# A change to a kernel

A Trainium2 kernel in raw Bass. Each change is traced through the code before it is run; then its result is given, and at the end why.

## The inputs

From the reference program:

~~~python
D_MODEL = 1024
BATCH = 1
SEQ = 256
DEPTH = 1
CHUNK = 64
GMLP_BLOCK = 128
GMLP_GROUPS = 4
GMLP_WIDTH = D_MODEL
GMLP_GROUP_DIM = GMLP_WIDTH // GMLP_GROUPS
SB_HEADS = 16
SB_HEAD_DIM = 64
SB_WIDTH = SB_HEADS * SB_HEAD_DIM
SB_QBLOCK = 128
D_FF = 2816
N_BRANCHES = 2
D_IN = 2 * GMLP_WIDTH + 3 * SB_WIDTH + N_BRANCHES * D_MODEL
EPS = 1e-6
DEPTH_2 = 2
N_HEADS = 16
HEAD_DIM = D_MODEL // N_HEADS
D_FF_2 = 4 * D_MODEL
N_A_LAYERS = DEPTH_2 // 2
N_B_LAYERS = DEPTH_2 - N_A_LAYERS
MOBA_BLOCK = 256
MOBA_TOPK = 3
MOBA_Q_CHUNK = 16
FOX_Q_BLOCK = 128
RMS_EPS = 1e-6
NEG_INF = -1e30
_drawn_inputs = setup_inputs
def setup_inputs(seed=0):
    out = dict(first_inputs(seed))
    for name, value in second_inputs(seed + 1).items():
        if name != "x":
            out[name + "_2"] = value
    return out
def setup_inputs(seed=0):
    import zlib
    import numpy as np
    out = dict(_drawn_inputs(seed))
    spreads = {}
    factors = {'b_gate': 5.164,
     'gmlp_ln_g': 4.17,
     'gmlp_ln_b': 3.738,
     'ff2_norm': 2.975,
     'attn_norm_2': 8.0,
     'kv_norm_2': 8.0,
     'mlp_norm_2': 3.553,
     'final_norm_2': 2.854}
    for name, (base, spread) in spreads.items():
        noise = np.random.default_rng([zlib.crc32(name.encode()), seed]).standard_normal(out[name].shape)
        drawn = base * np.exp(spread * noise) if base else spread * noise
        out[name] = __import__('jax').numpy.asarray(drawn.astype(out[name].dtype))
    for name, factor in factors.items():
        out[name] = (out[name] * factor).astype(out[name].dtype)
    return out
~~~

## The kernel

This version passes the check below. Parts that the changes do not touch are left out, as marked.

~~~python
from contextlib import ExitStack
import numpy as np
import concourse.bass as bass
from concourse import mybir
from concourse.alu_op_type import AluOpType as ALU
ACT = mybir.ActivationFunctionType
F32 = mybir.dt.float32
F32R = mybir.dt.float32r
BF16 = mybir.dt.bfloat16
I32 = mybir.dt.int32
AX_X = mybir.AxisListType.X
ds = bass.ds
P = 128
D = 1024
KT = D // P
TOK = 2
S = TOK * P
HEADS = 16
DH = 64
PAIRS = HEADS // 2
# ... lines 21 to 26 left out
GD = D // GROUPS
CHUNK = 64
EPS = 1e-6
NEG = -1e30
FAR = 1e33
# ... lines 32 to 68 left out
    now, at = {}, {}
    for name, adds in PHASES:
        at[name] = dict(now)
# ... lines 72 to 77 left out
def at(phase, key):
    return AT[phase].get(key, 0)
# ... lines 80 to 100 left out
def two_blocks(nc, x_in, ff1_norm, ff1_w_gate, ff1_w_up, ff1_w_down, mix_norm, w_in, b_gate, gmlp_ln_g,
# ... lines 102 to 105 left out
    with ctx:
        def sb(name, shape, dt=F32, scope=ctx):
            return scope.enter_context(nc.sbuf_tensor(name, shape, dt))
        def sem(name):
            return ctx.enter_context(nc.semaphore(name))
# ... lines 111 to 131 left out
        nones = sb("nones", [P, P])
# ... lines 133 to 135 left out
        rbc = sb("rbc", [P, S])
# ... lines 137 to 149 left out
        gates = sb("gates", [P, TOK, 2 * D], scope=one)
        ln_rows = sb("ln_rows", [P, 2, D], scope=one)
        wst = sb("wst", [P, GROUPS, P], scope=one)
        bn6 = sb("bn6", [P, TOK * GROUPS, 6], scope=one)
        bn2 = sb("bn2", [P, TOK * GROUPS, 2], scope=one)
        ln_rstd = sb("ln_rstd", [P, TOK * GROUPS], scope=one)
        one.close()
        two = ctx.enter_context(ExitStack())
        xq_hi = sb("xq_hi", [P, KT, S], F32R, scope=two)
        xq_lo = sb("xq_lo", [P, KT, S], F32R, scope=two)
        dist = sb("dist", [P, 3 * P], scope=two)
        mask = sb("mask", [P, 3 * P], scope=two)
        nslope = sb("nslope", [P, HEADS], scope=two)
        bias = sb("bias", [P, 2, 2, 3 * P], scope=two)
        dist_i = bias[:, 0, 0, :].bitcast(I32)
        wf = sb("wf", [P, KT, HEADS], scope=two)
        wf_hi = sb("wf_hi", [P, KT, HEADS], F32R, scope=two)
        wf_lo = sb("wf_lo", [P, KT, HEADS], F32R, scope=two)
        bf = sb("bf", [P, HEADS], scope=two)
        fz = sb("fz", [P, TOK, HEADS], scope=two)
        fe = sb("fe", [P, TOK, HEADS], scope=two)
# ... lines 171 to 177 stand in the diff
        landed = [sem(f"landed{n}") for n in range(RAW)]
        s = {name: sem(name) for name in (
            "hi_ready", "lo_ready", "used",
            "x_in", "rows_in", "gain_in", "gain_ready", "gain_cols", "gain_prod", "gain_in2", "blk1_in", "ws_ready", "wst_done",
            "ws_in", "pool_turns", "sp_turns", "const_done", "const2_done", "gate_in", "wf_in", "row2_in", "zero_done",
            "ms_done", "rms_done", "rstd_done", "rprod_done", "half_done", "diag_done", "rbc_ready", "rbc_done", "vall_done", "tr_ready", "tr_hi", "tr_lo",
            "up_done", "g_done", "nrm_done", "act_done", "h_done", "ht_hi", "ht_lo", "x_done", "rsq_done",
            "qt_done", "kt_done", "v_done", "z_ready", "r_ready",
            "abs_done", "exp_done", "ln_done", "sp_done", "spm_done", "w_done", "wm_done",
            "y_ready", "y_hi", "y_lo", "bias_done", "sm_done", "p_done", "rs_done", "pn_done",
# ... lines 188 to 194 stand in the diff
        qkv_moba = [tiles(moba_w_qkv_2[0])[:, :, n * D:(n + 1) * D] for n in range(3)]
        kv = tiles(w_kv_2)
        qkv_fox = [tiles(fox_w_q_2[0]), kv[:, :, 0:D], kv[:, :, D:2 * D]]
        qkv_stick = [win[:, :, (2 + n) * D:(3 + n) * D] for n in range(3)]
        wo = [tiles(w_o_2[n]) for n in range(2)]
        def turn_banks(phase):
            return bank[0:2] if phase in ("turn_ff1", "turn_ff2", "turn_mlp0", "turn_mlp1") else t_bank
# ... lines 202 to 207 left out
        def _(sp):
# ... lines 209 to 214 left out
            def small_loads():
                rows = [mix_norm[0:1], ff2_norm[0:1], attn_norm_2[0:1], attn_norm_2[1:2],
# ... lines 217 to 306 left out
            for tok in range(TOK):
                sp.wait_ge(s["x_done"], at("final2", "x_done") + tok + 1)
                sp.dma_start(out[0, tok * P:(tok + 1) * P, :], x[:, tok, :]).then_inc(s["stored"], 16)
            sp.wait_ge(s["stored"], 16 * TOK)
        @block.gpsimd
        def _(pool):
            count = {"n": 0}
            def const(ins, name="const_done"):
                ins.then_inc(s[name], 1)
                count["n"] += 1
                pool.wait_ge(s[name], count["n"])
            pool.memset(eps[:], EPS).then_inc(s["zero_done"], 1)
            const(pool.memset(ident[:], 0.0))
            const(pool.affine_select(out=ident[:], in_=ident[:], compare_op=ALU.not_equal, fill=1.0, base=0,
                                     pattern=[[-1, P]], channel_multiplier=1))
            const(pool.memset(ones[:], 1.0))
            const(pool.memset(nones[:], -1.0))
            const(pool.affine_select(out=tri[:], in_=ones[:], compare_op=ALU.is_ge, fill=0.0, base=0,
                                     pattern=[[1, P]], channel_multiplier=-1))
            const(pool.affine_select(out=ntri[:], in_=nones[:], compare_op=ALU.is_ge, fill=0.0, base=0,
                                     pattern=[[-1, P]], channel_multiplier=1))
# ... lines 328 to 332 left out
            for tok in range(TOK):
                pool.dma_start(gates[:, tok, :], b_gate.broadcast_to([P, 2 * D])).then_inc(s["gate_in"], 16)
            pool.dma_start(row_gain[:], final_norm.rearrange("(a n) -> a n", a=1).broadcast_to([P, D]))\
                .then_inc(s["gain_in2"], 16)
            def causal(buf, h):
                v = buf[:, h, 0:512].rearrange("p (b t) -> p b t", b=2)[:, :, 0:P]
                return pool.affine_select(out=v, in_=v, compare_op=ALU.is_gt, fill=0.0, base=0,
                                          pattern=[[0, 2], [1, P]], channel_multiplier=-1)
            def biases(phase, pr):
                if pr >= 2:
                    pool.wait_ge(s["sm_done"], at(phase, "sm_done") + 2 * pr - 2)
                for h in range(2):
                    n, v = 2 * pr + h, bias[:, pr % 2, h, :]
                    if phase == "moba":
# ... lines 347 to 355 stand in the diff
                    pool.wait_ge(s["y_ready"], own + pr - 1)
                    pool.sem_inc(s["pool_turns"], 1)
                else:
                    pool.wait_ge(s["y_ready"], own)
                    pool.wait_ge(s["vall_done"], at(phase, "vall_done") + 4)
                pool.tensor_copy(vn[:, e, :, :], side[:, :, ds(pr * P, P)]).then_inc(s["v_done"], 1)
                if phase != "stick":
# ... lines 363 to 371 left out
            def pairs(phase):
                if phase == "fox":
                    pool.wait_ge(s["cn_done"], 1)
# ... lines 375 to 384 left out
            def normalized(phase, n):
                pool.wait_ge(s["rbc_done"], at(phase, "rbc_done") + 1)
                by_token = rbc[:].unsqueeze(1).broadcast_to([P, 2, S])
                for m in range(n):
                    for part in range(2):
                        pool.wait_ge(s["g_done"], at(phase, "g_done") + 4 * m + 2 * part + 2)
                        pool.tensor_tensor(work[1][:, part, :].rearrange("p (a b) -> p a b", a=2),
                                           work[0][:, part, :].rearrange("p (a b) -> p a b", a=2), by_token,
                                           ALU.mult).then_inc(s["nrm_done"], 1)
# ... lines 394 to 396 left out
            for tok in range(TOK):
                v = a_uv[:, tok, 0:D]
                pool.wait_ge(s["ln_done2"], GROUPS * (tok + 1))
                pool.tensor_tensor(v, v, ln_rows[:, 0, :], ALU.mult).then_inc(s["lng_done"], 1)
                pool.wait_ge(s["lng_done"], tok + 1)
                pool.tensor_tensor(v, v, ln_rows[:, 1, :], ALU.add).then_inc(s["v_ln"], 1)
            pool.wait_ge(s["x_done"], at("turn_ff2", "x_done"))
            count["n"] = 0
            for t, base in ((0, 0), (P, P)):
                const(pool.iota(dist_i[:, t:t + P + base], pattern=[[-1, P + base]], base=base,
                                channel_multiplier=1), "const2_done")
            const(pool.tensor_copy(dist[:], dist_i[:]), "const2_done")
            const(pool.memset(mask[:], 0.0), "const2_done")
            for t, base in ((0, 0), (P, P)):
                for buf, fill in ((dist, FAR), (mask, NEG)):
                    v = buf[:, t:t + P + base]
                    const(pool.affine_select(out=v, in_=v, compare_op=ALU.is_ge, fill=fill, base=base,
                                             pattern=[[-1, P + base]], channel_multiplier=1), "const2_done")
            for h in range(HEADS):
                const(pool.memset(nslope[:, h:h + 1], -float(np.float32(2.0 ** (-8.0 * (h + 1) / HEADS)))),
                      "const2_done")
            pool.dma_start(wf[:], tiles(w_f_2)).then_inc(s["wf_in"], 16)
            pool.dma_start(bf[:], b_f_2.rearrange("(a n) -> a n", a=1).broadcast_to([P, HEADS]))\
                .then_inc(s["wf_in"], 16)
            normalized("ff2", N_FF)
            pool.wait_ge(s["x_done"], at("stat_moba", "x_done"))
            pool.dma_start(row_gain[:], final_norm_2.rearrange("(a n) -> a n", a=1).broadcast_to([P, D]))\
# ... lines 424 to 430 stand in the diff
            act.dma_start(gain_rows[0:8, :], ff1_norm.rearrange("a (k p) -> (a k) p", p=P))\
                .then_inc(s["gain_in"], 16)
            for tok in range(TOK):
                act.dma_start(x[:, tok, :], x_in[0, tok * P:(tok + 1) * P, :]).then_inc(s["x_in"], 16)
            def hi(c, i=0):
                if c >= UNITS:
                    return
                w = UNIT[c][0]
                act.wait_ge(landed[c % RAW], landed_value(c, i))
                act.wait_ge(s["used"], c + 1 + RING * i)
                act.activation(w_hi[:, c % RING, 0:w], raw[:, c % RAW, 0:w], ACT.Copy).then_inc(s["hi_ready"], 1)
# ... lines 442 to 453 left out
            def turned(phase, half, sets):
                banks = turn_banks(phase)
                for b in range(2):
                    act.wait_ge(s["tr_ready"], at(phase, "tr_ready") + 2 * half + b + 1)
                    for k in range(4 * half + 2 * b, 4 * half + 2 * b + 2):
                        for dst, g in sets:
                            src = banks[b][:, (k % 2) * S:(k % 2 + 1) * S]
                            scale = 1.0 if g is None else gain[:, 8 * g + k:8 * g + k + 1]
                            act.activation(dst[:, k, :], src, ACT.Copy, scale=scale).then_inc(s["tr_hi"], 1)
            def ffn(phase, n, stats):
                b, gated = at(phase, "units"), phase in ("ff1", "ff2")
                parts = 1 if gated else 2
                def chunk(c, m, before=lambda: None):
# ... lines 467 to 471 left out
                    if gated:
                        if m == 0:
                            act.wait_ge(s["rbc_ready"], at(phase, "rbc_ready") + 1)
                            act.activation(rbc[:], bank[0][:, 0:S], ACT.Copy).then_inc(s["rbc_done"], 1)
# ... lines 476 to 481 left out
                    for t in range(parts):
                        act.wait_ge(s["h_done"], at(phase, "h_done") + parts * m + t + 1)
                        src = work[2][:, 1, :] if gated else work[1][:, t, :]
                        act.activation(flat(ht_hi[:, 2 * t:2 * t + 2, :]), src, ACT.Copy).then_inc(s["ht_hi"], 1)
# ... lines 486 to 490 left out
            def attention(phase, soft, turn_b, stats):
# ... lines 492 to 494 left out
                def values(e):
                    consumed(act, b + 4 * e + 3)
                    for tok in range(TOK):
                        act.activation(side[:, tok, e * 512:(e + 1) * 512], bank[2 * e + tok][:], ACT.Copy,
                                       scale=rstd[:, tok:tok + 1]).then_inc(s["vall_done"], 1)
                def first_part(pr, e):
                    for h in range(2):
                        if soft:
                            act.wait_ge(s["sm_done"], own + 2 * pr + h + 1)
                            for t, cols in ((0, slice(0, P)), (1, slice(P, 3 * P))):
                                ins = act.activation(work[1][:, h, cols], work[0][:, h, cols], ACT.Exp,
                                                     scale=-1.0, bias=mx[:, h, t:t + 1],
                                                     accum_out=rsum[:, h, t:t + 1])
                            ins.then_inc(s["p_done"], 1)
                        else:
                            act.wait_ge(s["z_ready"], hp + 2 * pr + h + 1)
                            act.activation(work[0][:, h, 0:3 * P], bank[4 + 2 * e + h][:, 0:3 * P], ACT.Abs)\
                                .then_inc(s["abs_done"], 1)
                    if not soft:
                        for h in range(2):
                            act.wait_ge(s["abs_done"], own + 2 * pr + h + 1)
                            act.activation(work[0][:, h, 0:3 * P], work[0][:, h, 0:3 * P], ACT.Exp, scale=-1.0)\
                                .then_inc(s["exp_done"], 1)
                        for h in range(2):
                            act.wait_ge(s["exp_done"], own + 2 * pr + h + 1)
                            act.activation(work[0][:, h, 0:3 * P], work[0][:, h, 0:3 * P], ACT.Ln, bias=1.0)\
                                .then_inc(s["ln_done"], 1)
                def second_part(pr, e):
                    for h in range(2):
                        act.wait_ge(s["r_ready"], hp + 2 * pr + h + 1)
                        src = t_bank[h] if soft else bank[4 + 2 * e + h]
                        act.activation(work[2][:, h, 0:3 * P], src[:, 0:3 * P], ACT.Copy if soft else ACT.Exp)\
                            .then_inc(s["w_done"], 1)
# ... lines 528 to 541 stand in the diff
                stats()
                act.wait_ge(s["rstd_done"], at(phase, "rstd_done"))
                act.preload_act_table_set("natural_log_exp_and_others")
                hi(b + 6)
                hi(b + 7)
# ... lines 547 to 559 stand in the diff
                    act.wait_ge(s["fabs_done"], 1)
# ... lines 561 to 573 stand in the diff
                b, n = at(phase, "units"), dict(PHASES)[phase]["units"] // RING
                def body(i):
                    for e in range(2):
                        for j in range(4):
                            hi(b + 4 * e + AHEAD + j, i)
# ... lines 579 to 677 left out
        def _(dve):
            def lo(c, i=0):
                if c >= UNITS:
                    return
                w = UNIT[c][0]
                dve.wait_ge(s["hi_ready"], c + 1 + RING * i)
                dve.tensor_tensor(w_lo[:, c % RING, 0:w], raw[:, c % RAW, 0:w],
                                  w_hi[:, c % RING, 0:w].bitcast(F32), ALU.subtract).then_inc(s["lo_ready"], 1)
# ... lines 686 to 710 left out
            def ffn(phase, n, stats):
                b, gated = at(phase, "units"), phase in ("ff1", "ff2")
                def chunk(c, m, before=lambda: None):
# ... lines 714 to 731 left out
                    else:
                        for t in range(2):
                            dve.wait_ge(s["g_done"], at(phase, "g_done") + 4 * m + 2 * t + 2)
                            dve.scalar_tensor_tensor(work[1][:, t, :], work[0][:, t, :], 0.0, work[0][:, t, :],
                                                     ALU.max, ALU.mult).then_inc(s["h_done"], 1)
# ... lines 737 to 749 left out
            def diagonal(phase):
                dve.wait_ge(s["rstd_done"], at(phase, "rstd_done"))
                for tok in range(TOK):
                    ins = dve.tensor_scalar(diag[:, tok, :], ident[:], rstd[:, tok:tok + 1], None, ALU.mult)
                ins.then_inc(s["diag_done"], 1)
            def squared_root(phase):
                root(phase)
                dve.wait_ge(s["rstd_done"], at(phase, "rstd_done") + 2)
                dve.tensor_tensor(rstd_sq[:], rstd[:], rstd[:], ALU.mult).then_inc(s["rsq_done"], 1)
# ... lines 759 to 770 left out
            def attention(phase, kind, turn_b, stats):
# ... lines 772 to 774 left out
                def q_evac(c, i, e):
                    consumed(dve, c + 1, i)
                    dve.scalar_tensor_tensor(qt[:, e, :], q_bank[:, 0:S], float(DH) ** -0.5, rbc[:],
                                             ALU.mult, ALU.mult).then_inc(s["qt_done"], 1)
                def k_evac(c, i, e):
                    consumed(dve, c + 3, i)
                    dve.tensor_tensor(kt[:, e, :], k_bank[:, 0:S], rbc[:], ALU.mult).then_inc(s["kt_done"], 1)
                def first_part(pr):
                    if kind == "stick":
                        return
                    for h in range(2):
                        dve.wait_ge(s["z_ready"], hp + 2 * pr + h + 1)
                        dve.wait_ge(s["bias_done"], at(phase, "bias_done") + 2 * pr + h + 1)
                        a, z, c = work[0][:, h, :], bank[4 + h], bias[:, pr % 2, h, :]
                        dve.tensor_tensor_reduce(a[:, 0:P], z[:, 0:P], c[:, 0:P], -1.0, FAR, ALU.add, ALU.min,
# ... lines 790 to 796 stand in the diff
                            dve.scalar_tensor_tensor(work[1][:, h, 0:3 * P], bank[4 + 2 * e + h][:, 0:3 * P], 0.0,
                                                     work[0][:, h, 0:3 * P], ALU.max, ALU.add)\
                                .then_inc(s["sp_done"], 1)
                        else:
                            dve.wait_ge(s["p_done"], own + 2 * pr + h + 1)
                            dve.reciprocal(rinv[:, h, :], rsum[:, h, :]).then_inc(s["rs_done"], 1)
                            dve.wait_ge(s["rs_done"], own + 2 * pr + h + 1)
                            for t, cols in ((0, slice(0, P)), (1, slice(P, 3 * P))):
                                v = work[1][:, h, cols]
                                ins = dve.tensor_scalar(v, v, rinv[:, h, t:t + 1], None, ALU.mult)
                            ins.then_inc(s["pn_done"], 1)
                def y_part(pr):
# ... lines 809 to 824 stand in the diff
                stats()
# ... lines 826 to 832 stand in the diff
                    for tok in range(TOK):
                        ins = dve.scalar_tensor_tensor(fz[:, tok, :], t_bank[0][:, tok * HEADS:(tok + 1) * HEADS],
                                                       rstd[:, tok:tok + 1], bf[:], ALU.mult, ALU.add)
                    ins.then_inc(s["fz_done"], 1)
# ... lines 837 to 861 stand in the diff
                def body(b, i, m0):
                    for e in range(2):
                        for j in range(4):
                            lo(b + 4 * e + AHEAD + j, i)
# ... lines 866 to 871 left out
            def gate_bias(m, e, c, i):
                for tok in range(TOK):
                    consumed(dve, c, i)
                    g = gates[:, tok, ds(m * 512, 512)]
                    dve.scalar_tensor_tensor(g, bank[2 * e + tok][:], rstd[:, tok:tok + 1], g,
                                             ALU.mult, ALU.add).then_inc(s["pj_done"], 1)
            def gated(phase, half):
                def evac(m, e, c, i):
                    for tok in range(TOK):
# ... lines 881 to 883 left out
                        if half:
                            dve.tensor_tensor(v, bank[2 * e + tok][:], g, ALU.mult).then_inc(s["pj_done"], 1)
                        else:
                            t = work[1][:, tok, :]
                            dve.tensor_tensor(t, bank[2 * e + tok][:], g, ALU.mult).then_inc(s["pj_done"], 1)
                            dve.wait_ge(s["pj_done"], at(phase, "pj_done") + 2 * m + tok + 1)
                            dve.tensor_tensor(v, v, t, ALU.add).then_inc(s["m_done"], 1)
# ... lines 891 to 904 left out
            dve.tensor_copy(gain[:, 0:8], bank[2][:, 0:8]).then_inc(s["gain_cols"], 1)
# ... lines 906 to 911 left out
            def first_stats():
# ... lines 913 to 915 left out
                dve.tensor_copy(gain[:, 8:76], bank[2][:, 8:76]).then_inc(s["gain_cols"], 1)
# ... lines 917 to 945 left out
            for n in range(TOK * GROUPS):
# ... lines 947 to 950 left out
                dve.scalar_tensor_tensor(u, bank[4 + 2 * tok + g // 2][:, (g % 2) * GD:(g % 2 + 1) * GD],
                                         gain[:, 64 + g:65 + g], u, ALU.add, ALU.mult).then_inc(s["ya_done"], 1)
# ... lines 953 to 993 left out
            def two_roots():
                dve.wait_ge(s["gain_in2"], 16)
                final("stat_final1")
                root("stat_moba")
                dve.wait_ge(s["rstd_done"], at("moba", "rstd_done"))
                dve.tensor_tensor(rstd[:], rstd[:], rstd_f[:], ALU.mult).then_inc(s["rprod_done"], 1)
            dve.wait_ge(s["const2_done"], 8 + HEADS)
            attention("moba", "moba", lambda: turned("turn_moba", 1, [(xt_lo, xt_hi, 10)]), two_roots)
            w_o("w_o0", lambda: turned("turn_mlp0", 0, [(xt_lo, xt_hi, 5)]))
            turned("turn_mlp0", 1, [(xt_lo, xt_hi, 5)])
            ffn("mlp0", N_MLP, lambda: squared_root("stat_mlp0"))
            fox_sets = [(xt_lo, xt_hi, 7), (xq_lo, xq_hi, 4)]
            dve.wait_ge(s["rsq_done"], 1)
            ffn_end("mlp0", None, lambda: turned("turn_fox", 0, fox_sets))
            dve.wait_ge(s["wf_hi_done"], 1)
            dve.tensor_tensor(wf_lo[:], wf[:], wf_hi[:].bitcast(F32), ALU.subtract).then_inc(s["wf_lo_done"], 1)
            attention("fox", "fox", lambda: turned("turn_fox", 1, fox_sets), lambda: root("stat_fox"))
# ... lines 1011 to 1018 left out
        def _(pe):
            def ready(c, i=0):
                pe.wait_ge(s["lo_ready"], RING + c + 1 + RING * i)
            def three(dst, a, b, first, last):
                for n, (p, q) in enumerate(((a[1], b[0]), (a[0], b[0]), (a[0], b[1]))):
                    ins = pe.matmul(dst, p, q, start=first and n == 0, stop=last and n == 2)
# ... lines 1025 to 1031 left out
            def turn(phase, src, half, sets=1, wait=None):
# ... lines 1033 to 1036 left out
                for b in range(2):
                    for k in range(4 * half + 2 * b, 4 * half + 2 * b + 2):
                        for tok in range(TOK):
                            o = (k % 2) * S + tok * P
                            ins = pe.transpose(banks[b][:, o:o + P], src[:, tok, k * P:(k + 1) * P], ident[:])
                    ins.then_inc(s["tr_ready"], 1)
# ... lines 1043 to 1045 left out
            def rows_times(c, i, banks, src, js=range(4), first_wait=None, hooks={}):
                for j in js:
                    if j in hooks:
                        hooks[j]()
                    ready(c + j, i)
                    if first_wait:
                        first_wait(j)
                    w = slot(c + j, 2, 1024)
                    for k in (2 * j, 2 * j + 1):
                        for tok in range(TOK):
                            ins = three(banks[tok][:], part(src, k, tok_cols(tok)), [v[:, k % 2, :] for v in w],
                                        k == 0, k == KT - 1)
                    ins.then_inc(s["used"], 1)
            def stationary(phase, sets=1):
                return lambda j: pe.wait_ge(s["tr_lo"], at(phase, "tr_lo") + sets * (2 * j + 2))
            def token_rows(phase):
                pe.wait_ge(s["diag_done"], at(phase, "diag_done") + 1)
                dst = bank[0] if phase in ("ff1", "ff2") else rbc_bank
                for tok in range(TOK):
                    ins = pe.matmul(dst[:, tok * P:(tok + 1) * P], ones[:], diag[:, tok, :], start=True, stop=True)
                ins.then_inc(s["rbc_ready"], 1)
            def ffn(phase, turn_phase, n, start, end, third=lambda: None, opening=lambda: None):
# ... lines 1068 to 1070 left out
                def up(c, m, first_wait=None, hooks={}):
                    for j in range(4):
# ... lines 1073 to 1078 left out
                        for q in range(4):
# ... lines 1080 to 1082 left out
                            for k in (2 * j, 2 * j + 1):
                                pe.matmul(up_bank[q][:, 0:S], w_l[:, k % 2, cols], xt_hi[:, k, :],
                                          start=k == 0, stop=False, skip_group_check=True)
                                ins = pe.matmul(up_bank[q][:], w_h[:, k % 2, cols], flat(xt[:, k, :, :]),
                                                start=False, stop=k == KT - 1, skip_group_check=True)
                            if j == 3 and q < 3:
                                ins.then_inc(s["up_done"], 1)
                        ins.then_inc(s["used"], 1)
                def down(c, m, last):
                    for j in range(4):
# ... lines 1093 to 1099 left out
                        for k in range(n_k):
                            row = (j % 2) * n_k + k
                            for tok in range(TOK):
                                ins = three(bank[2 * half + tok][:], part((ht_hi, ht_lo), row, tok_cols(tok)),
                                            [v[:, k, :] for v in w], m == 0 and row == 0,
                                            last and row == tiles_in - 1)
                        ins.then_inc(s["used"], 1)
# ... lines 1107 to 1109 left out
                for m in range(n - 1):
                    up(b + RING * m + 4, m + 1)
                    if m == 0:
                        if gated:
                            pe.wait_ge(s["rbc_done"], at(phase, "rbc_done") + 1)
# ... lines 1115 to 1117 left out
            def attention(phase, kind, turn_phase, turn_b, fill):
# ... lines 1119 to 1122 left out
                xkv = (xt_hi, xt_lo)
                def z_bank(e, h):
                    return bank[4 + 2 * e + h] if kind == "stick" else bank[4 + h]
                def project(c, i, n):
                    ready(c + n, i)
                    dst, src = ((q_bank, xq), (k_bank, xkv))[n // 2]
                    w = slot(c + n, 4, 512)
                    for k in range(4 * (n % 2), 4 * (n % 2) + 4):
                        ins = three(dst[:, 0:S], [v[:, k % 4, :] for v in w], part(src, k, slice(0, S)),
                                    k == 0, k == KT - 1)
                    ins.then_inc(s["used"], 1)
                def scores(pr, e):
                    pe.wait_ge(s["qt_done"], at(phase, "qt_done") + pr + 1)
                    pe.wait_ge(s["kt_done"], at(phase, "kt_done") + pr + 1)
                    qk = []
                    for h in range(2):
                        rows = slice(h * DH, (h + 1) * DH)
                        qk.append((qt[rows, e, :], kt[rows, e, :], z_bank(e, h)))
                    if kind == "stick":
                        for q, k, z in qk:
                            pe.matmul(z[:, 0:S], k[:, 0:P], q[:, 0:S], start=True, stop=True)
                        for q, k, z in qk:
                            pe.matmul(z[:, S:3 * P], k[:, P:S], q[:, P:S], start=False, stop=True,
                                      skip_group_check=True).then_inc(s["z_ready"], 1)
                        return
                    for q, k, z in qk:
                        pe.matmul(z[:, 0:P], q[:, 0:P], k[:, 0:P], start=True, stop=True)
# ... lines 1150 to 1164 stand in the diff
                            pe.wait_ge(s["spm_done"], at(phase, "spm_done") + 2 * pr + h + 1)
                            z, sp = z_bank(e, h), work[1]
                            pe.matmul(z[:, 0:S], ntri[:], sp[:, h, 0:S], start=False, stop=True,
                                      skip_group_check=True)
                            pe.matmul(z[:, P:S], nones[:], sp[:, h, S:3 * P], start=False, stop=True,
                                      skip_group_check=True)
                            ins = pe.matmul(z[:, S:3 * P], ntri[:], sp[:, h, S:3 * P], start=False, stop=True,
                                            skip_group_check=True)
                        else:
                            pe.wait_ge(s["pn_done"], at(phase, "pn_done") + 2 * pr + h + 1)
                            for o in range(3):
                                ins = pe.transpose(t_bank[h][:, o * P:(o + 1) * P],
                                                   work[1][:, h, o * P:(o + 1) * P], ident[:])
                        ins.then_inc(s["r_ready"], 1)
                def weighted(pr, e):
# ... lines 1180 to 1184 left out
                    for h in range(2):
                        rows = slice(h * DH, (h + 1) * DH)
                        pe.matmul(y_bank[rows, 0:S], vn[:, e, 0, rows], work[2][:, h, 0:S],
                                  start=True, stop=False)
                    for h in range(2):
                        rows = slice(h * DH, (h + 1) * DH)
                        ins = pe.matmul(y_bank[rows, P:S], vn[:, e, 1, rows], work[2][:, h, S:3 * P],
                                        start=False, stop=True)
                    ins.then_inc(s["y_ready"], 1)
                def cycle(c, i, pr, e):
# ... lines 1195 to 1205 stand in the diff
                        for k in range(KT):
                            ins = three(t_bank[0][:, tok * HEADS:(tok + 1) * HEADS],
# ... lines 1208 to 1217 stand in the diff
                    pe.matmul(ctp[0:HEADS, 0:P], l0, tri[:], start=True, stop=True)
                    pe.matmul(ctp[0:HEADS, P:S], l0, ones[:], start=True, stop=False)
                    pe.matmul(ctp[0:HEADS, P:S], l1, tri[:], start=False, stop=True)
                    pe.matmul(cnp[:, 0:HEADS], tri[:], l0, start=True, stop=True)
# ... lines 1222 to 1234 stand in the diff
                    for n in range(4):
                        project(b + 12, 0, n)
                pe.wait_ge(s["vall_done"], at(phase, "vall_done") + 4)
                for i in range(0, PAIRS // 2 - 1):
                    cycle(b + 16, i, 2 * i, 0)
                    cycle(b + 20, i, 2 * i + 1, 1)
                middle(PAIRS - 2, 0)
# ... lines 1242 to 1249 left out
                pe.wait_ge(s["y_lo"], at(phase, "y_lo") + PAIRS - 1)
                weighted(PAIRS - 1, 1)
                fill(3)
            def chunk(phase, c, i, m, e, src, first_wait=None, hooks={}, bank_wait=False):
                if bank_wait:
                    pe.wait_ge(s["pj_done"], at(phase, "pj_done") + 2 * m - 2)
                rows_times(c, i, bank[2 * e:2 * e + 2], src, first_wait=first_wait, hooks=hooks)
            def fill_with(phase, src, first_wait=None):
                return lambda j: rows_times(at(phase, "units"), 0, bank[0:2], src, (j,), first_wait)
# ... lines 1259 to 1265 left out
            pe.transpose(bank[2][:, 0:8], gain_rows[0:8, :], ident[0:8, 0:8]).then_inc(s["gain_ready"], 1)
# ... lines 1267 to 1270 left out
            def small_turns():
                pe.wait_ge(s["gain_cols"], 1)
                pe.wait_ge(s["rows_in"], 16 * 9)
                pe.transpose(bank[2][:, 0:76], gain_rows[0:76, :], ident[0:76, 0:76]).then_inc(s["gain_ready"], 1)
                pe.wait_ge(s["ws_in"], 16)
                for g in range(GROUPS):
                    ins = pe.transpose(bank[3][:, g * P:(g + 1) * P], ws[:, g, :], ident[:])
                ins.then_inc(s["ws_ready"], 1)
# ... lines 1279 to 1284 left out
            pe.wait_ge(s["y_lo"], PAIRS)
# ... lines 1286 to 1346 left out
~~~

## The check

Each version is built for the chip and then run in the instruction-level simulator with its race detector on. The run must end, and the outputs must be finite and agree with the reference within bounds. A version can fail by a data race, a semaphore race, a deadlock, NaN or inf, wrong values, a read of memory that it has not written, or a refusal by the build. The simulator fills memory that was never written with NaN and refuses most reads of bytes that still belong to an earlier tile.

## Change 1, to the kernel above

~~~diff
--- before.py
+++ after.py
@@ -171,7 +171,8 @@
         logf = sb("logf", [P, TOK, HEADS], scope=two)
         cn = sb("cn", [P, TOK, HEADS], scope=two)
         ct = sb("ct", [HEADS, S], scope=two)
-        c_row = sb("c_row", [1, HEADS * S], scope=two)
+        c_all = sb("c_all", [P, HEADS, S], scope=two)
+        c_dram = nc.dram_tensor("c_dram", [HEADS, S], F32, kind="Internal").ap()
         bank = [ctx.enter_context(nc.psum_tensor(f"bank{n}", [P, 512], F32)) for n in range(8)]
         up_bank, t_bank = bank[4:8], bank[6:8]
         q_bank, k_bank, y_bank, rbc_bank = bank[0], bank[1], bank[3], bank[4]
@@ -188,7 +189,7 @@
             "pj_done", "gelu_done", "gate_done", "bn_done", "bna_done", "lns_done", "lnr_done", "ln_done2",
             "lng_done", "v_ln", "smix_ready", "ya_done", "prod_done", "m_done",
             "wf_hi_done", "wf_lo_done", "f_ready", "fz_done", "fabs_done", "fexp_done", "fln_done", "logf_done",
-            "c_ready", "ct_done", "cn_done", "c_row_in", "stored")}
+            "c_ready", "ct_done", "cn_done", "ct_out", "c_all_in", "stored")}
         def tiles(w):
             return w.rearrange("(k p) n -> p k n", p=P)
         win, wba, wbb, wout = (tiles(w[0]) for w in (w_in, w_branch_a, w_branch_b, w_out))
@@ -347,9 +348,11 @@
                         pool.tensor_scalar(v, dist[:], nslope[:, n:n + 1], None, ALU.mult)\
                             .then_inc(s["bias_done"], 1)
                     else:
-                        pool.tensor_scalar(v[:, 0:P], mask[:, 0:P], cn[:, 0, n:n + 1], None, ALU.add)
-                        pool.tensor_scalar(v[:, P:3 * P], mask[:, P:3 * P], cn[:, 1, n:n + 1], None, ALU.add)\
-                            .then_inc(s["bias_done"], 1)
+                        pool.wait_ge(s["c_all_in"], 16 * (n // 4 + 1))
+                        for t, cols in ((0, slice(0, P)), (1, slice(P, 3 * P))):
+                            pool.tensor_tensor(v[:, cols], mask[:, cols], c_all[:, n, 0:(t + 1) * P], ALU.subtract)
+                            ins = pool.tensor_scalar(v[:, cols], v[:, cols], cn[:, t, n:n + 1], None, ALU.add)
+                        ins.then_inc(s["bias_done"], 1)
             def pair(phase, pr, e, old):
                 own = at(phase, "y_ready")
                 if old:
@@ -424,7 +427,11 @@
                 .then_inc(s["row2_in"], 16)
             pairs("moba")
             pool.wait_ge(s["ct_done"], 1)
-            pool.dma_start(c_row[:].rearrange("a (h t) -> a h t", h=HEADS), ct[:]).then_inc(s["c_row_in"], 16)
+            pool.dma_start(c_dram[:, :], ct[:]).then_inc(s["ct_out"], 16)
+            pool.wait_ge(s["ct_out"], 16)
+            for h in range(0, HEADS, 4):
+                rows = c_dram[h:h + 4, :].rearrange("(a h) t -> a h t", a=1)
+                pool.dma_start(c_all[:, h:h + 4, :], rows.broadcast_to([P, 4, S])).then_inc(s["c_all_in"], 16)
             pairs("fox")
         @block.scalar
         def _(act):
@@ -528,14 +535,14 @@
                 def y_part(pr):
                     act.wait_ge(s["y_ready"], at(phase, "y_ready") + pr + 1)
                     act.activation(yt_hi[:, ds(pr, 1), :], y_bank[:, 0:S], ACT.Copy).then_inc(s["y_hi"], 1)
-                def cycle(c, i, pr, e):
-                    hi(c, i)
-                    hi(c + 1, i)
+                def cycle(c, pr, e):
                     second_part(pr, e)
-                    hi(c + 2, i)
+                    hi(c + 4)
                     first_part(pr + 1, 1 - e)
-                    hi(c + 3, i)
+                    hi(c + 5)
                     y_part(pr)
+                    hi(c + 6)
+                    hi(c + 7)
                 hi(b + 4)
                 turn_b()
                 hi(b + 5)
@@ -547,13 +554,6 @@
                 if phase == "moba":
                     act.wait_ge(s["rprod_done"], 1)
                 values(0)
-                for u in range(8, 12):
-                    hi(b + u)
-                values(1)
-                act.wait_ge(s["rbc_ready"], at(phase, "rbc_ready") + 1)
-                act.activation(rbc[:], rbc_bank[:, 0:S], ACT.Copy).then_inc(s["rbc_done"], 1)
-                hi(b + 12)
-                hi(b + 13)
                 if phase == "fox":
                     act.wait_ge(s["fz_done"], 1)
                     act.activation(fe[:], fz[:], ACT.Abs).then_inc(s["fabs_done"], 1)
@@ -561,13 +561,21 @@
                     act.activation(fe[:], fe[:], ACT.Exp, scale=-1.0).then_inc(s["fexp_done"], 1)
                     act.wait_ge(s["fexp_done"], 1)
                     act.activation(fe[:], fe[:], ACT.Ln, bias=1.0).then_inc(s["fln_done"], 1)
-                hi(b + 14)
-                hi(b + 15)
+                for u in range(8, 12):
+                    hi(b + u)
+                values(1)
+                act.wait_ge(s["rbc_ready"], at(phase, "rbc_ready") + 1)
+                act.activation(rbc[:], rbc_bank[:, 0:S], ACT.Copy).then_inc(s["rbc_done"], 1)
+                for u in range(12, 16):
+                    hi(b + u)
                 first_part(0, 0)
-                for i in range(0, PAIRS // 2 - 1):
-                    cycle(b + 16, i, 2 * i, 0)
-                    cycle(b + 20, i, 2 * i + 1, 1)
-                cycle(b + 40, 0, PAIRS - 2, 0)
+                for u in range(16, 20):
+                    hi(b + u)
+                for pr in range(PAIRS - 2):
+                    cycle(b + 16 + 4 * pr, pr, pr % 2)
+                second_part(PAIRS - 2, 0)
+                first_part(PAIRS - 1, 1)
+                y_part(PAIRS - 2)
                 second_part(PAIRS - 1, 1)
                 y_part(PAIRS - 1)
             def chunks(phase, evac=None):
@@ -790,7 +798,8 @@
                                                  mx[:, h, 0:1])
                         dve.tensor_tensor_reduce(a[:, P:3 * P], z[:, P:3 * P], c[:, P:3 * P], -1.0, FAR, ALU.add,
                                                  ALU.min, mx[:, h, 1:2]).then_inc(s["sm_done"], 1)
-                def second_part(pr, e):
+                def second_part(pr):
+                    e = pr % 2
                     for h in range(2):
                         if kind == "stick":
                             dve.wait_ge(s["ln_done"], own + 2 * pr + h + 1)
@@ -809,16 +818,20 @@
                     dve.wait_ge(s["y_hi"], at(phase, "y_hi") + pr + 1)
                     dve.tensor_tensor(yt_lo[:, ds(pr, 1), :], y_bank[:, 0:S],
                                       yt_hi[:, ds(pr, 1), :].bitcast(F32), ALU.subtract).then_inc(s["y_lo"], 1)
-                def cycle(c, i, pr, e, project=True):
-                    for u in range(3):
-                        lo(c + u, i)
+                def cycle(c, pr, e):
                     first_part(pr + 1)
-                    lo(c + 3, i)
-                    second_part(pr + 1, 1 - e)
+                    lo(c + 4)
+                    if kind == "stick":
+                        lo(c + 5)
+                        q_evac(c, 0, e)
+                    second_part(pr + 1)
+                    if kind != "stick":
+                        q_evac(c, 0, e)
+                        lo(c + 5)
                     y_part(pr)
-                    if project:
-                        q_evac(c, i, e)
-                        k_evac(c, i, e)
+                    lo(c + 6)
+                    k_evac(c, 0, e)
+                    lo(c + 7)
                 lo(b + 4)
                 turn_b()
                 lo(b + 5)
@@ -826,7 +839,7 @@
                 if phase == "moba":
                     dve.wait_ge(s["rprod_done"], 1)
                 diagonal(phase)
-                for u in range(6, 14):
+                for u in (6, 7):
                     lo(b + u)
                 if kind == "fox":
                     dve.wait_ge(s["f_ready"], 1)
@@ -837,25 +850,40 @@
                     dve.wait_ge(s["fln_done"], 1)
                     dve.scalar_tensor_tensor(logf[:], fz[:], 0.0, fe[:], ALU.min, ALU.subtract)\
                         .then_inc(s["logf_done"], 1)
+                for u in range(8, 12):
+                    lo(b + u)
+                if kind == "fox":
+                    dve.wait_ge(s["c_ready"], 1)
+                    dve.tensor_copy(ct[:], t_bank[1][0:HEADS, 0:S]).then_inc(s["ct_done"], 1)
+                    dve.tensor_copy(cn[:].rearrange("p a b -> p (a b)"), t_bank[0][:, 0:TOK * HEADS])\
+                        .then_inc(s["cn_done"], 1)
+                    dve.wait_ge(s["cn_done"], 1)
+                for u in (12, 13):
+                    lo(b + u)
                 dve.wait_ge(s["rbc_done"], at(phase, "rbc_done") + 1)
                 q_evac(b + 8, 0, 0)
                 lo(b + 14)
                 lo(b + 15)
                 k_evac(b + 8, 0, 0)
                 if kind == "fox":
-                    dve.wait_ge(s["c_ready"], 1)
-                    dve.tensor_copy(ct[:], t_bank[1][0:HEADS, 0:S]).then_inc(s["ct_done"], 1)
-                    dve.tensor_copy(cn[:].rearrange("p a b -> p (a b)"), t_bank[0][:, 0:TOK * HEADS])\
-                        .then_inc(s["cn_done"], 1)
-                    dve.wait_ge(s["cn_done"], 1)
+                    q_evac(b + 12, 0, 1)
+                    k_evac(b + 12, 0, 1)
                 first_part(0)
-                second_part(0, 0)
-                q_evac(b + 12, 0, 1)
-                k_evac(b + 12, 0, 1)
-                for i in range(0, PAIRS // 2 - 1):
-                    cycle(b + 16, i, 2 * i, 0)
-                    cycle(b + 20, i, 2 * i + 1, 1)
-                cycle(b + 40, 0, PAIRS - 2, 0, False)
+                lo(b + 16)
+                second_part(0)
+                if kind != "fox":
+                    q_evac(b + 12, 0, 1)
+                    lo(b + 17)
+                    k_evac(b + 12, 0, 1)
+                else:
+                    lo(b + 17)
+                lo(b + 18)
+                lo(b + 19)
+                for pr in range(PAIRS - 2):
+                    cycle(b + 16 + 4 * pr, pr, pr % 2)
+                first_part(PAIRS - 1)
+                second_part(PAIRS - 1)
+                y_part(PAIRS - 2)
                 y_part(PAIRS - 1)
             def chunks(phase, evac=None):
                 b, n = at(phase, "units"), dict(PHASES)[phase]["units"] // RING
@@ -1150,15 +1178,7 @@
                     for h, (q, k, z) in enumerate(qk):
                         ins = pe.matmul(z[:, P:3 * P], q[:, P:S], k[:, 0:S], start=False,
                                         stop=True, skip_group_check=True)
-                        if kind == "moba":
-                            ins.then_inc(s["z_ready"], 1)
-                    if kind == "fox":
-                        for h, (q, k, z) in enumerate(qk):
-                            c = c_row[0:1, ds((2 * pr + h) * S, S)]
-                            pe.matmul(z[:, 0:P], nones[0:1, :], c_row[0:1, ds((2 * pr + h) * S, P)],
-                                      start=False, stop=True, skip_group_check=True)
-                            pe.matmul(z[:, P:3 * P], nones[0:1, :], c, start=False, stop=True,
-                                      skip_group_check=True).then_inc(s["z_ready"], 1)
+                        ins.then_inc(s["z_ready"], 1)
                 def middle(pr, e):
                     for h in range(2):
                         if kind == "stick":
@@ -1195,11 +1215,11 @@
                     middle(pr, e)
                     scores(pr + 1, 1 - e)
                     project(c, i, 0)
+                    project(c, i, 1)
                     weighted(pr, e)
-                    for n in (1, 2, 3):
-                        project(c, i, n)
+                    project(c, i, 2)
+                    project(c, i, 3)
                 rows_times(b, 0, bank[0:2], xkv, first_wait=stationary(turn_phase, sets), hooks={1: turn_b})
-                rows_times(b + 4, 0, bank[2:4], xkv)
                 if kind == "fox":
                     pe.wait_ge(s["wf_lo_done"], 1)
                     for tok in range(TOK):
@@ -1208,10 +1228,8 @@
                                         part(xkv, k, tok_cols(tok)), [v[:, k, :] for v in (wf_hi, wf_lo)],
                                         k == 0, k == KT - 1)
                     ins.then_inc(s["f_ready"], 1)
+                rows_times(b + 4, 0, bank[2:4], xkv)
                 token_rows(phase)
-                pe.wait_ge(s["vall_done"], at(phase, "vall_done") + 2)
-                for n in range(4):
-                    project(b + 8, 0, n)
                 if kind == "fox":
                     pe.wait_ge(s["logf_done"], 1)
                     l0, l1, ctp, cnp = logf[:, 0, :], logf[:, 1, :], t_bank[1], t_bank[0]
@@ -1222,13 +1240,16 @@
                     pe.matmul(cnp[:, HEADS:2 * HEADS], ones[:], l0, start=True, stop=False)
                     pe.matmul(cnp[:, HEADS:2 * HEADS], tri[:], l1, start=False, stop=True)\
                         .then_inc(s["c_ready"], 1)
+                pe.wait_ge(s["vall_done"], at(phase, "vall_done") + 2)
+                for n in range(4):
+                    project(b + 8, 0, n)
                 if kind == "fox":
                     pe.wait_ge(s["qt_done"], at(phase, "qt_done") + 1)
-                    pe.wait_ge(s["kt_done"], at(phase, "kt_done") + 1)
                     for n in range(4):
+                        if n == 2:
+                            pe.wait_ge(s["kt_done"], at(phase, "kt_done") + 1)
                         project(b + 12, 0, n)
                     pe.wait_ge(s["cn_done"], 1)
-                    pe.wait_ge(s["c_row_in"], 16)
                     scores(0, 0)
                 else:
                     scores(0, 0)
~~~

### Trace

1. The diff, in order.
 - Storage: `c_row` [1, 4096] goes; `c_all` [P, 16, 256] and DRAM `c_dram` [16, 256] come. `c_row_in` becomes `ct_out` and `c_all_in`.
 - Pool `biases`, fox arm: wait on `c_all_in`, `tensor_tensor` into `v`, `tensor_scalar` on `v` in place, `bias_done`.
 - Pool before `pairs("fox")`: one DMA out of `ct`, four broadcast DMAs into `c_all`.
 - ACT: `cycle` now linear over `pr`, calling `hi(c + 4)` to `hi(c + 7)`; fox `fe` chain before `hi(b + 8)`.
 - DVE: `second_part(pr)`, new `cycle`, `ct`/`cn` evacuation earlier, new prologue and tail.
 - PE: the two `c_row` matmuls go, `z_ready` on every second score matmul; gate projection before `rows_times(b + 4)`, cumulative sums before `project(b + 8)`; `weighted` after two projections.

2. Space. `c_row` is 16 × 256 × 4 = 16384 bytes in the free dimension, reserved on all partitions although it has one row. `c_all` is also 16 × 256 × 4 = 16384 bytes. Growth is zero.

3. Shapes of the bias. With t=0, `v[:, 0:128]`, `mask[:, 0:128]` and `c_all[:, n, 0:128]` agree. With t=1, `v[:, 128:384]` is 256 wide and `c_all[:, n, 0:256]` is 256. All operands are in SBUF, which Pool can access. The value is mask − c_key + c_query. The old form was mask + `cn` plus a PE product of −1 with `c_row`, so the sum is the same mathematically.

4. DRAM trip. `ct` is written by DVE and `pool.wait_ge(s["ct_done"], 1)` precedes the DMA. `pool.wait_ge(s["ct_out"], 16)` stands between the write of `c_dram` and its four reads. The reads of h = 0, 4, 8, 12 fill heads 0–3, 4–7, 8–11 and 12–15. The Trainium skill's DMA page asks for a wait on the first DMA's full count, and it is present.

5. Do the waits on `c_all_in` identify the right DMA? All four are issued without waits between them, each adding 16. Head 0 waits for 16, head 4 for 32, head 8 for 48, head 12 for 64. The same page says that DMAs sharing a semaphore can fill a lower count with each other's engine completions. The waits for 16, 32 and 48 can therefore pass early; only 64 is exact. This is a possible fault, dependent on how completions mix or on how strictly one queue is judged. It remains open.

6. Pool same-engine dependency. For n=0, t=0 the stream is
 `pool.tensor_tensor(v[:, cols], mask[:, cols], c_all[:, n, 0:(t + 1) * P], ALU.subtract)`
 then `ins = pool.tensor_scalar(v[:, cols], v[:, cols], cn[:, t, n:n + 1], None, ALU.add)`.
 The first has no `then_inc`, and no wait precedes the second, which reads and rewrites the same 128 columns. Is there any ordering edge? `c_all_in` was waited before the first. `bias_done` is on the last instruction only. So there is no completion edge.

7. How this kernel treats the same dependency elsewhere on Pool: the layer norm code multiplies `v` with `.then_inc(s["lng_done"], 1)`, executes `pool.wait_ge(s["lng_done"], tok + 1)`, and then adds in place. `const` also waits after each instruction, for example between `memset` of `mask` and its `affine_select`. On silicon each Q7 core works in order on its own 16 partitions, and here both instructions use identical partitions; the stale read that the Trainium skill's GPSIMD page describes concerns partitions of different cores. That limits the silicon hazard, yet the detector asks for an ordering between accesses and the code supplies none. The pattern is repeated for t=1 and for all 16 heads.

8. Fox gate bank. The gate projection writes `t_bank[0]` earlier now. Could a turn still be read there? `rows_times(b, ...)` with `stationary` waits at j=3 for `tr_lo` + 2 × 8 = 16, all evacuations of two sets. Closed. The cumulative sums overwrite it after `logf_done`, which follows the DVE read for `fz`.

9. Removal of `pe.wait_ge(s["c_row_in"], 16)`. That wait also ordered PE after the DVE read of `t_bank[1]` for `ct`. Now `middle(0, 0)` writes `t_bank[1]` after `pn_done`. DVE reached that through `bias_done`, Pool's bias followed `ct_done`, so the chain holds.

10. Fox prologue for deadlock. DVE does lo 6, 7, then waits `f_ready`; PE needs units 0–3 and `wf_lo_done`. ACT waits `fz_done` before `hi(b + 8)`, and DVE issues `fz` before `lo(b + 8)`. DVE waits `c_ready` after lo 8–11; PE needs units 4–7 and `logf_done`. Then `q_evac(b + 12)` needs units 12 and 13, whose lo stand earlier, and PE waits only `qt_done` + 1 before n=0. `kt_done` + 1 before n=2 matches `k_evac(b + 8)`. No cycle.

11. Steady cycles. First trip pr=0, moba: PE runs `middle(0)`, `scores(1)`, units 16, 17, `weighted(0)`, units 18, 19. DVE has done lo 16–19 already, and `q_evac(b + 16)` needs unit 17, before `y_part(0)`. ACT `hi(b + 20)` needs unit 12 used. Middle, pr=3: c = b+28; hi/lo 32–35 need units 24–27. Last, pr=5: c = b+36, hi/lo 40–43, the old `cycle(b + 40, ...)` range. No unit is skipped or doubled, and pair pr+2 lands in slot pr % 2.

12. Early writes in stick. `second_part(1)` writes `work[1]` while PE `middle(0)` read it. DVE's `q_evac` waits for unit 17, issued after `middle(0)`, and `ln_done` follows ACT's `r_ready` wait. At the tail, `second_part(7)` relies on `ln_done`, which comes after ACT's `second_part(6)`. Closed. The contents of `weighted`'s opening waits are left out; its `y_part` consumers are still issued in pair order.

13. Weighing. Schedule, banks and space hold. Two faults remain, both in the new fox bias. The in-place Pool pair lacks an ordering on every schedule. The shared `c_all_in` count comes slightly earlier in program order, but needs completions from different DMAs to mix or a strict semaphore check. The forecast is a data race at Pool's `tensor_scalar` on `bias`, with a semaphore race on `c_all_in` as the main alternative.

Verdict before the run: it fails with a data race (chance of passing: 14 in 100).

### Result

The version failed with a semaphore race.

~~~text
SemaphoreRace: Pool (I-1509) waits for semaphore $193 c_all_in >= 16, which can be met by Pool (I-1503) (incremented it to 16) and also by Pool (I-1506) (incremented it to 64): on hardware the wait may pass after either.
~~~

## Trying a fix

Step 5 found this fault. I-1509 is head 0's wait for 16; I-1503 and I-1506, two of the four broadcast DMAs, are unordered and can each satisfy it. The wait must count all four, 64 in total; that needs no further semaphore.

~~~diff
--- before.py
+++ after.py
@@ -349,5 +349,5 @@
                             .then_inc(s["bias_done"], 1)
                     else:
-                        pool.wait_ge(s["c_all_in"], 16 * (n // 4 + 1))
+                        pool.wait_ge(s["c_all_in"], 16 * (HEADS // 4))
                         for t, cols in ((0, slice(0, P)), (1, slice(P, 3 * P))):
                             pool.tensor_tensor(v[:, cols], mask[:, cols], c_all[:, n, 0:(t + 1) * P], ALU.subtract)
~~~

Only the four DMAs raise `c_all_in`, so 64 is reached after all have landed, in whichever order. Pool issues all four before `pairs("fox")`, so the stricter wait adds no cycle, and no space is used. The main risk is that the first message hid a second fault: the in-place pair of step 6. Both instructions start at partition 0, so each core keeps its own partitions, which limits the silicon hazard. Chance of passing: 68 in 100.

The patched version failed with a data race.

~~~text
RaceCondition: Single-core race (core 0)
READ(bias) without proper synchronization with prior op WRITE(bias) which is Pool instruction #162, but this READ is only synchronized with Pool instructions through #156.
Prior Instruction I-1509 :  PL TensorTensor wait:S[c_all_in]>=64 out=[dt.float32@bias_set:[[1536, 128], [1, 128]]] in=[dt.float32@mask_set:[[384, 128], [1, 128]], dt.float32@c_all_set:[[4096, 128], [1, 128]]] op=AluOpType.subtract 
Current Instruction I-1510 :  PL TensorScalarPtr out=[dt.float32@bias_set:[[1536, 128], [1, 128]]] in=[dt.float32@bias_set:[[1536, 128], [1, 128]], dt.float32@cn_set:[[32, 128], [1, 1]]] op0=AluOpType.add reverse0=False op1=AluOpType.bypass reverse1=False apply_transpose=False is_tensor_scalar_addr=False is_scalar_tensor_tensor=False is_tensor_tensor_scan=False negate_second_output=False 
~~~

### A second try, on top of the first

The first try's fault is gone: I-1509 now waits for 64 and no semaphore race is reported. It hid the fault foreseen in step 6. I-1509, the `tensor_tensor` for head 0 at t=0, is Pool instruction #162 and writes 128 columns of `bias`. I-1510, the `tensor_scalar` next to it, reads those columns, but is synchronized with Pool only through #156. The change split the former single add into two dependent instructions without an increment or a wait between them, so program order alone joins them, and the check does not accept that. The t=1 half and every later head repeat the slip. A completion count raised by each subtraction and awaited before its addition is required. `bias_done` cannot serve, because DVE counts it once per head. A new count reaches 2n + t + 1 after part t of head n.

~~~diff
--- before.py
+++ after.py
@@ -190,5 +190,5 @@
             "lng_done", "v_ln", "smix_ready", "ya_done", "prod_done", "m_done",
             "wf_hi_done", "wf_lo_done", "f_ready", "fz_done", "fabs_done", "fexp_done", "fln_done", "logf_done",
-            "c_ready", "ct_done", "cn_done", "ct_out", "c_all_in", "stored")}
+            "c_ready", "ct_done", "cn_done", "ct_out", "c_all_in", "c_sub", "stored")}
         def tiles(w):
             return w.rearrange("(k p) n -> p k n", p=P)
@@ -351,5 +351,7 @@
                         pool.wait_ge(s["c_all_in"], 16 * (HEADS // 4))
                         for t, cols in ((0, slice(0, P)), (1, slice(P, 3 * P))):
-                            pool.tensor_tensor(v[:, cols], mask[:, cols], c_all[:, n, 0:(t + 1) * P], ALU.subtract)
+                            pool.tensor_tensor(v[:, cols], mask[:, cols], c_all[:, n, 0:(t + 1) * P], ALU.subtract)\
+                                .then_inc(s["c_sub"], 1)
+                            pool.wait_ge(s["c_sub"], 2 * n + t + 1)
                             ins = pool.tensor_scalar(v[:, cols], v[:, cols], cn[:, t, n:n + 1], None, ALU.add)
                         ins.then_inc(s["bias_done"], 1)
~~~

Each addition now waits for exactly the subtraction before it, in both column ranges and for all 16 heads, and the last wait is 32. Only Pool raises and awaits `c_sub`, in program order, so the wait can neither deadlock nor be met by another writer. One semaphore is added. What remains is a fault later in the fox schedule that both messages hid; steps 8 to 12 find none on the printed lines. Chance of passing: 77 in 100.

The patched version passed the check.

The pass confirms the two edits together; the patched version was not run on a chip. They cure both reported faults: the full count and a real wait before each addition. The calls of `biases` stand in left-out lines; that the stricter wait makes no deadlock is borne out by the pass. Head 0 now waits for all four loads, so its overlap with the later three is given up. "The wait must count all four" is too strict: one semaphore for each load, awaited by the heads that it fills, would also cure the race and keep that overlap. "A completion count raised by each subtraction and awaited before its addition is required" is too strict: one wait after both subtractions of a head would order both additions.

## Why change 1 failed

For DMAs on one semaphore, an increment that a wait did not count is safe only when it is ordered after that wait or after the increments that the wait counted. Loads issued together before the wait have neither order. The Trainium skill's DMA page gives the mechanism: each engine posts its own +1, so later loads can fill the count.

Before the change one load raised `c_row_in`, so 16 was the full count.

The second rule is the check's: a Pool instruction that reads what an earlier Pool instruction wrote needs a completion wait or an explicit drain between them, and program order on Pool does not stand in for it. The old bias wrote each column range once and never read it back on Pool.

A chip can be harmed by the first fault: the bias may read rows of `c_all` that have not landed. The page reports stale partitions on trn2 from such sharing.

The trace in hindsight. Step 5 found the fault that was reported first, but left the point open. Step 13 then went wrong in its ranking. It admitted that `c_all_in` comes earlier in program order, yet put it second as depending on "a strict semaphore check". The rule that step 5 cited already closed the question.

Step 6 was right too: with the count mended, the first try's run reported the pair that it named. Step 13's data race was thus a real second fault, hidden by the first. Step 7 also holds in both halves. The check asks for an order that the code did not supply. The limit on the silicon hazard stands because cores are counted from the operand's start partition and the operands of both instructions start at 0; with different starts the same partitions could fall to different cores. Here the full count mends what a chip could meet, while the wait on `c_sub` supplies the order that the check asks for.

To carry over. When a change issues several DMAs on one semaphore without waits between them, a later wait below the full total is a semaphore race, unless the increments that it does not count are ordered after it or after those that it counts; rank it by where that wait stands in program order, before hazards on the instructions behind it, and mend those hazards too, because the first report hides them.
